# A change to a kernel

A Trainium2 kernel in Tile. Each change is traced through the code before it is run; then its result is given, and at the end why.

## The inputs

From the reference program:

~~~python
D_MODEL = 1024
BATCH = 1
SEQ = 256
DEPTH = 2
GRID_W = 64
CTX_LEN = 256
EPS = 1e-6
N_MOD = 6
SSD_HEADS = 16
SSD_HEAD_DIM = 64
SSD_INNER = SSD_HEADS * SSD_HEAD_DIM
SSD_GROUPS = 4
SSD_STATE = 128
SSD_CONV = 5
SSD_CHUNK = 128
SSD_BC = SSD_GROUPS * SSD_STATE
SSD_CONV_DIM = SSD_INNER + 2 * SSD_BC
SSD_STATE_COLS = SSD_CONV_DIM + 2 * SSD_HEADS
CF_CH = 1024
CF_KERNEL = 31
AB_IN = SSD_INNER + SSD_STATE_COLS + 2 * CF_CH
AB_OUT = SSD_INNER + CF_CH
HG_HEADS = 8
HG_DK = 128
HG_DV = D_MODEL // HG_HEADS
HG_KEY = HG_HEADS * HG_DK
HG_VAL = HG_HEADS * HG_DV
HG_CHUNK = 64
HG_IN = HG_KEY + 2 * HG_VAL + 2 * HG_KEY
N_EXPERTS = 16
N_EXPERT_GROUPS = 4
EXPERTS_PER_GROUP = N_EXPERTS // N_EXPERT_GROUPS
TOP_K = 2
D_EXPERT = 512
N_EVEN = (DEPTH + 1) // 2
N_ODD = DEPTH // 2
kernel_name = "hybrid_ssd_conformer_hgrn2_moe_dit"
~~~

The reference program's inputs, by name, type and shape:

~~~text
x: float32 [1, 256, 1024]
c: float32 [1, 1024]
ctx: float32 [1, 256, 1024]
c_ctx: float32 [1024]
mod_w: float32 [2, 1024, 6144]
mod_b: float32 [2, 6144]
norm_mix_g: float32 [2, 1024]
norm_ffn_g: float32 [2, 1024]
router_w: float32 [1024, 16]
router_b: float32 [16]
moe_w_gate: float32 [2, 16, 1024, 512]
moe_w_up: float32 [2, 16, 1024, 512]
moe_w_down: float32 [2, 16, 512, 1024]
ab_w_in: float32 [1, 1024, 5152]
ssd_conv_w: float32 [1, 5, 2048]
ssd_conv_b: float32 [1, 2048]
ssd_dt_bias: float32 [1, 2, 16]
ssd_a_log: float32 [1, 2, 16]
ssd_d: float32 [1, 16]
ssd_norm_g: float32 [1, 1024]
cf_dw_w: float32 [1, 31, 1024]
cf_dw_b: float32 [1, 1024]
cf_ln_g: float32 [1, 1024]
cf_ln_b: float32 [1, 1024]
ab_w_out: float32 [1, 2048, 1024]
hg_w_in: float32 [1, 1024, 5120]
hg_lb: float32 [2, 1024]
hg_norm_g: float32 [1, 128]
hg_w_out: float32 [1, 1024, 1024]
final_norm_g: float32 [1024]
~~~

## The kernel

This version passes the check below. Parts that the changes do not touch are left out, as marked.

~~~python
from contextlib import ExitStack
import concourse.bass as bass
import concourse.tile as tile
from concourse import mybir
F32 = mybir.dt.float32
BF16 = mybir.dt.bfloat16
F32R = mybir.dt.float32r
I32 = mybir.dt.int32
AF = mybir.ActivationFunctionType
ALU = mybir.AluOpType
AX = mybir.AxisListType
PSUM = bass.MemoryType.PSUM
DRAM = bass.MemoryType.DRAM
D = 1024
EPS = 1e-6
NH = 16
HP = 64
NEXP = 16
def bc(ap, shape):
    return ap.to_broadcast(shape)
# ... lines 21 to 25 left out
        self.tiles = {}
        self.loaded = 0
        self.rings = []
        self.held = False
# ... lines 30 to 34 left out
    def ring(self, tiles, last=None):
        self.rings.append((list(tiles), len(self.plan) if last is None else self.index[last] + 1))
        self.fill()
    def hold(self, held, fence=None):
        self.held, self.fence = held, fence
        self.fill()
    def until(self, key=None, fence=None):
        self.limit = 1 << 30 if key is None else self.index[key] + 1
        self.fence = fence
        self.fill()
# ... lines 45 to 62 left out
    def get(self, key):
        return self.tiles[key][0]
    def done(self, key):
        _, r, t = self.tiles.pop(key)
        r.append(t)
        self.fill()
def build(tc, I, out, dbg=None, stop=None, marks=None):
    nc = tc.nc
    ctx = ExitStack()
    def mark(label):
        if marks is not None:
            marks.append((label, int(nc.get_next_instruction_name()[2:])))
    PE, DV, SC, GP, SY = nc.tensor, nc.vector, nc.scalar, nc.gpsimd, nc.sync
# ... lines 76 to 79 left out
    def mm(o, l, r, start=True, stop=True):
        PE.matmul(o, l, r, start=start, stop=stop, skip_group_check=True)
    const = ctx.enter_context(tc.tile_pool(name="const", bufs=1))
    ringp = ctx.enter_context(tc.tile_pool(name="ringp", bufs=1))
    wp = ctx.enter_context(tc.tile_pool(name="wp", bufs=2))
    dram = ctx.enter_context(tc.tile_pool(name="dram", bufs=1, space=DRAM))
# ... lines 86 to 88 left out
    def ps_accn(i):
        return ps.tile([128, 512], F32, name=f"acc{i}", tag=f"acc{i}", bufs=1)
    def ps_acc():
        nacc[0] += 1
        return ps_accn(nacc[0] % 4)
    def ps_tr():
        return ps.tile([128, 512], F32, name="tr", tag="tr", bufs=2)
    def ps_y(shape=(128, 512)):
        return ps.tile(list(shape), F32, name="y", tag="y", bufs=2)
    live, pend = [], []
# ... lines 99 to 123 left out
        def done(self):
            self.free = True
# ... lines 126 to 159 left out
    TMP = Slots((lambda: wp.tile([128, 512], F32, name="tmp", tag="tmp", bufs=2), 2))
    S = Stream(nc)
# ... lines 162 to 168 left out
        for kh in range(2):
# ... lines 170 to 206 left out
        for hf in range(2):
# ... lines 208 to 212 left out
    moe_last = [("d", l, NEXP - 1, 1) for l in range(2)]
    def plan_hb(b):
        for kh in range(2):
            S.add(("hb", b, kh), rows(hw_in, 512 * kh, 4, 512 * b, 512))
    for hb in range(2):
# ... lines 218 to 225 left out
    for kh in range(2):
        plan_mod(1, 10 + kh)
        for hf in range(2):
            S.add(("ho", hf, kh), rows(hw_out, 512 * kh, 4, 512 * hf, 512))
    plan_moe(1)
    wbase = ctx.enter_context(tc.tile_pool(name="wbase", bufs=1))
    stack_m = ExitStack()
    mid = stack_m.enter_context(tc.tile_pool(name="mid", bufs=1))
# ... lines 234 to 242 left out
    S.ring([ringp.tile([128, 2048], F32, name=f"wring{i}") for i in range(3)])
# ... lines 244 to 251 left out
    def load_rows(name, ap, eng):
        n = ap.shape[0]
        where[name] = pos[0]
        o = 0
        while o < n:
            g, r = divmod(pos[0], 128)
            m = min(n - o, 128 - r)
            eng.dma_start(prow[r:r + m, g, :], ap[o:o + m])
            o += m
            pos[0] += m
    def chunks(ap):
        if len(ap.shape) == 1:
            return ap.rearrange("(k p) -> k p", p=128)
        return ap.rearrange("l (k p) -> (l k) p", p=128)
    jp = tmpc.tile([128, 128], I32, name="jp")
    GP.iota(jp, pattern=[[1, 128]], base=0, channel_multiplier=-1)
# ... lines 268 to 270 left out
    load_rows("cf_w", chunks(I["cf_dw_w"][0]), GP)
    load_rows("cf_b", chunks(I["cf_dw_b"][0]), GP)
    load_rows("cf_lng", chunks(I["cf_ln_g"][0]), GP)
    load_rows("cf_lnb", chunks(I["cf_ln_b"][0]), GP)
    load_rows("sc_w", chunks(I["ssd_conv_w"][0]), GP)
# ... lines 276 to 281 stand in the diff
    dtb = const.tile([32, 1], F32, name="dtb")
    GP.dma_start(dtb, I["ssd_dt_bias"][0].rearrange("d (h o) -> (d h) o", o=1))
    def bcast_load(name, ap, n, eng=GP):
        t = const.tile([128, n], F32, name=name)
        eng.dma_start(t, bass.AP(tensor=ap.tensor, offset=ap.offset, ap=[[0, 128], [1, n]]))
# ... lines 287 to 295 left out
        DV.tensor_scalar(t, jp, 0.0, None, op0=op)
        return t
    ident = mask("ident", ALU.is_equal)
# ... lines 299 to 319 left out
    def par(name, i=0, n=1):
        o = where[name] + i
        return pcolf[:, o:o + n]
    modc = [const.tile([128, 48, 2], F32, name=f"modc{l}") for l in range(2)]
# ... lines 324 to 336 left out
        acc = ps_acc()
        for kh in range(2):
# ... lines 339 to 348 left out
    def mod_gain(dst, l, v, gname, k0=0, n=8):
# ... lines 350 to 352 left out
        for _ in row_bcast_steps(dst, col):
            pass
    def row_bcast_steps(dst, col):
        for hf in range(2):
# ... lines 357 to 367 left out
    class Pieces:
        def __init__(self):
            self.lst, self.ready, self.n, self.pos, self.held, self.bufs = [], {}, 0, 0, [], []
        def buffers(self, units, end=None):
            self.bufs.append(([(u[:, 0:1024], u[:, 1024:2048]) for u in units], end))
        def ahead(self):
            while self.n < len(self.lst):
                f = self.lst[self.n]
                r = next((r for r, end in self.bufs if r and (end is None or self.n < end)), None)
                key = getattr(f, "key", None)
# ... lines 378 to 386 left out
        def next(self, keep=False):
            if not keep:
                self.release()
            self.ahead()
            v, r, b = self.ready.pop(self.pos)
            self.pos += 1
            self.held.append((r, b))
# ... lines 394 to 400 stand in the diff
            if w.shape[1] == 8:
                v = w[:, :, 128 * i:128 * i + 128]
# ... lines 403 to 408 left out
        f.key = key
        return f
    mark("norm")
    def unit(pool, name, dt=F32):
        return pool.tile([128, 2048], dt, name=name, tag=name, bufs=1)
    def quarter(u, i):
        return u[i // 4][:, 512 * (i % 4):512 * (i % 4) + 512]
    um = [unit(mid, f"um{i}") for i in range(7)]
# ... lines 417 to 422 left out
    for t in range(4):
        ss = const.tile([128, 1], F32, name="ss", tag="ss", bufs=4)
        SC.activation(wp.tile([128, D], BF16, name="sqd", tag="tmp", bufs=2), xld[t], AF.Square, accum_out=ss)
        r = rstd_of(ss, D, "rst")
        DV.tensor_scalar(xld[t], xld[t], r, None, op0=ALU.mult)
# ... lines 428 to 431 left out
    def to_channels(p, k, gain, shift, hi, lo):
        tmp = wp.tile([128, 512], F32, name="tmp", tag="tmp", bufs=2)
# ... lines 434 to 439 left out
    for hf in range(2):
# ... lines 441 to 462 left out
    def cm_gemm(acc, w, hh, hl, n=512, c0=0, step=lambda us: None):
# ... lines 464 to 476 left out
        return bass.AP(tensor=a.tensor, offset=a.offset, ap=[list(a.ap[0]), [79, 4], [1, 64]])
    US = Slots((lambda: eap.tile([128, UL], F32, name="u", tag="u", bufs=NU), NU))
    CA = Slots((lambda: eap.tile([128, 572], F32, name="ca", tag="ca", bufs=2), 2))
    SGS = Slots((lambda: eap.tile([128, 512], F32, name="sg", tag="sg", bufs=2), 2))
# ... lines 481 to 489 left out
        sg = sgs.ap
# ... lines 491 to 525 left out
        acc = ACC.main()
        cm_gemm(acc.ap, next_piece(), hh, hl, step=bg)
        pend.append(lambda: sink(acc))
    mods_done = set()
    def mod_task(l, b, slots=ACC):
        acc = slots.main()
        for kh in range(2):
# ... lines 533 to 571 left out
        for _ in range(3):
# ... lines 573 to 612 left out
        for hf in range(2):
            for kh in range(2):
                lst += [piece(("o", part, hf, kh), i, i == 1) for i in range(2)]
    def moe_pieces(l):
        def down(e):
            return [("d", l, e, hf) for hf in range(2)]
        n0 = len(lst)
        keys = []
        for e in range(NEXP):
            keys += [(n, l, e, kh) for n in "gu" for kh in range(2)] + (down(e - 1) if e else [])
        for key in keys + down(NEXP - 1):
# ... lines 624 to 630 stand in the diff
        lst += blk(4 + hb, (GP if hb else DV, GP)) + blk(6 + hb)
        lst += [piece(("hq", j), i, i == 1) for j in (2 * hb, 2 * hb + 1) for i in range(2)]
# ... lines 633 to 639 stand in the diff
    lbc = const.tile([128, 5, 8], F32, name="lbc")
    def lower_bounds():
        h0, h1 = par("hg_lb", 0, 8), par("hg_lb", 8, 8)
        DV.tensor_tensor(lbc[:, 0], h0, h1, op=ALU.max)
        DV.tensor_tensor(lbc[:, 1], h0, lbc[:, 0], op=ALU.subtract)
# ... lines 645 to 671 left out
        SC.activation(e, e, AF.Exp, scale=-1.0)
        yield
        DV.tensor_scalar(mx, xdt, 0.0, None, op0=ALU.max)
        DV.tensor_scalar(zz, e, 2.0, None, op0=ALU.add)
        DV.reciprocal(zz, zz)
        DV.tensor_tensor(zz, zz, e, op=ALU.mult)
        DV.tensor_tensor(z2, zz, zz, op=ALU.mult)
# ... lines 679 to 682 left out
        DV.scalar_tensor_tensor(rr, rr, 1.0, zz, op0=ALU.add, op1=ALU.mult)
# ... lines 684 to 709 left out
    def stile(name, shape, bufs=1, dt=F32):
        return sp.tile(list(shape), dt, name=name, tag=name, bufs=bufs)
    def heads(x):
        return x.rearrange("p c (b q) -> p (c b) q", q=64)
    def hb(x, d, t, h0=0, n=16):
# ... lines 715 to 717 left out
    XD, SEG, SCS = slots("xd", [128, 4, 64], 8), slots("seg", [128, 4, 128], 2), slots("sc", [128, 4, 128], 4)
# ... lines 719 to 728 left out
        for name, d, t, src in (("b1", 1, 1, None), ("f0", 0, 0, None), ("f1", 0, 1, "f0"), ("b0", 1, 0, "b1"),
                                ("b3", 1, 3, "b0"), ("f2", 0, 2, "f1")):
# ... lines 731 to 795 left out
        sg = yield from SEG.take()
        SC.activation(sg.ap.rearrange("p h l -> p (h l)"), p.ap, AF.Exp)
        p.done()
        while t not in CB:
# ... lines 800 to 887 left out
    og = sto_.enter_context(tc.tile_pool(name="og", bufs=1))
    uo = [unit(og, f"uo{i}", F32R if i < 4 else F32) for i in range(5)]
    oh, ol = ([quarter(uo, 8 * j + c) for c in range(8)] for j in range(2))
# ... lines 891 to 905 left out
        SC.activation(oh[i], sz, AF.Copy, scale=par("ssd_g", i))
# ... lines 907 to 926 left out
        cm_task(lambda acc, i=i: begin(z_gate(i, acc)))
# ... lines 928 to 933 left out
    xp = ctx.enter_context(tc.tile_pool(name="xp", bufs=1, side="right"))
    X = xp.tile([128, 4, D], F32, name="X")
# ... lines 936 to 938 left out
    DV.tensor_reduce(esel, ident.rearrange("p (j i) -> p i j", i=32)[:, 0:16, :], axis=AX.X, op=ALU.add)
    rb2 = xp.tile([128, 2, 16], F32, name="rb2")
    ssq = xp.tile([128, 4, 2], F32, name="ssq")
    rs = xp.tile([128, 4], F32, name="rs")
    epsc = xp.tile([128, 2], F32, name="epsc")
# ... lines 944 to 949 stand in the diff
    LT = Slots()
    LT.kinds = SZ.kinds + YQ.kinds
# ... lines 952 to 958 stand in the diff
        GP.memset(wrg, 0.0)
        for i in sorted(set(streams)):
            DV.tensor_tensor(wrg[:, :, i, 0:16], wr, bc(A4[l][:, :, i:i + 1], [128, 8, 16]), op=ALU.mult)
# ... lines 962 to 970 left out
    def router_pair(X, streams, xg, pr, hf):
        ts, i = (2 * pr, 2 * pr + 1), streams[2 * pr]
        sl, last = slice(512 * hf, 512 * hf + 512), 2 * pr + 2 == len(streams)
# ... lines 974 to 1013 left out
        if hf:
# ... lines 1015 to 1020 left out
            for j, t in enumerate(ts):
                mm(RT["l"].ap[:, 16 * t:16 * t + 16], x.ap[:, 128 * j:128 * j + 128], esel)
            x.done()
            if not last:
# ... lines 1025 to 1031 stand in the diff
        if c < D:
            SC.activation(v[:, c:], v[:, c:], AF.Copy, scale=rs[:, t:t + 1])
# ... lines 1034 to 1040 stand in the diff
    DV.memset(lsel, 0.0)
    for j in range(4):
        DV.memset(lsel[32 * j:32 * j + 1, :], 1.0)
# ... lines 1044 to 1055 left out
        while None in co:
# ... lines 1057 to 1064 left out
        SC.activation(mus.ap, pb.ap, AF.Copy, scale=1.0 / D)
# ... lines 1066 to 1110 left out
    def until(f):
        n = 0
        while not f():
            step()
            n += 1
            assert n < 500
    def tm_block(lhs, nt, sink, parts=1):
        accs, pieces = {}, []
        for s in range(parts):
            ts = range(nt // parts * s, nt // parts * (s + 1))
            accs.update((t, ACC.main()) for t in ts)
            for j in range(4):
# ... lines 1123 to 1135 left out
                if s:
                    P.release(1)
                    P.ahead()
    begin(rows_m2())
    begin(layer_norm())
    for part in (0, 1):
# ... lines 1142 to 1148 stand in the diff
                m = m2r[1 if t < 2 else 0]
                x = OT.now()
                if part:
                    DV.tensor_tensor(x.ap, acc.ap, m[:, sl], op=ALU.mult)
# ... lines 1153 to 1181 left out
    BIG = 1024.0
# ... lines 1183 to 1185 left out
    iot = const.tile([128, 96], F32, name="iot")
    GP.iota(iot, pattern=[[1, 96]], base=1, channel_multiplier=0, allow_small_or_imprecise_dtypes=True)
    tokf = const.tile([128, 2, 4], F32, name="tokf")
    for i in range(2):
        GP.iota(tokf[:, i], pattern=[[256 >> i, 4]], base=-int(BIG), channel_multiplier=2 >> i,
                allow_small_or_imprecise_dtypes=True)
    def beats(dst, v):
        def upper(d):
            DV.tensor_tensor(dst[:, :, d:d + 5 * (3 - d) + 1:5], v[:, :, 0:4 - d], v[:, :, d:4], op=ALU.is_ge)
        def lower(d):
            DV.tensor_tensor(dst[:, :, 4 * d:4 * d + 5 * (3 - d) + 1:5], v[:, :, d:4], v[:, :, 0:4 - d], op=ALU.is_gt)
        for d in (1, 2, 3):
            upper(d)
        for d in (1, 2, 3):
# ... lines 1200 to 1234 stand in the diff
        RT["l"].done()
        for i in sorted(set(streams)):
            t0, n = streams.index(i), streams.count(i)
            DV.tensor_tensor(sco[:, t0:t0 + n], sco[:, t0:t0 + n], bc(rb2[:, i:i + 1], [128, n, 16]), op=ALU.add)
# ... lines 1239 to 1246 left out
        wn, o2, q = (mt(n, [128, nt, 16]) for n in ("wn", "o2", "q"))
        oo = mt("oo", [128, nt, 16], dt=BF16)
        DV.tensor_reduce(gs.rearrange("p t g -> p (t g)"), pr, axis=AX.X, op=ALU.max)
        beats(bt, sel4)
        beats(vb, gs)
        wins_of(wn.rearrange("p t e -> p (t e)"), bt.bitcast(F32))
        wins_of(gw.rearrange("p t g -> p (t g)"), vb)
        DV.tensor_scalar(gw, gw, 3.0, None, op0=ALU.is_equal)
# ... lines 1255 to 1279 stand in the diff
            oh = mt("oneh", [128, nt, CAP], dt=F32R)
            DV.tensor_tensor(oh, bc(iot[:, None, 0:CAP], [128, nt, CAP]), bc(rank, [128, nt, CAP]), op=ALU.is_equal)
            yield
            yield
            p = ps_tr()
            for t in range(nt):
                mm(p[0:CAP, 0:4], oh[:, t], col[:, t], t == 0, t == nt - 1)
# ... lines 1287 to 1295 stand in the diff
                                  in_offset=bass.IndirectOffsetOnAxis(ap=ig[:, :1], axis=0),
                                  bounds_check=T - 1, oob_is_err=False)
        def scatter(y, ir):
            n = GP.indirect_dma_start(out=yD[:, :], out_offset=bass.IndirectOffsetOnAxis(ap=ir[:, :1], axis=0),
                                      in_=y, in_offset=None, bounds_check=2 * T - 1, oob_is_err=False)
# ... lines 1301 to 1303 left out
        IR = {}
        live = []
# ... lines 1306 to 1312 left out
        def stage_a(e):
            for r in slots(rv[:, :, 0:1, e].bitcast(F32), rv[:, :, 1:5, e]):
                if r is None:
                    yield
            ir, ig, ws = r
            IR[e] = (ir, ws)
            yield
            gather(xg[e % 2], ig)
            yield
# ... lines 1322 to 1326 left out
        def stage_b(e):
            hi, lo = (x.rearrange("p (k l) -> p k l", k=8) for x in xh[2 * (e % 2):2 * (e % 2) + 2])
            XT[e] = (hi, lo)
            pp = []
            for hf in range(2):
                p = ps_tr()
                for c in range(4):
                    k = 4 * hf + c
                    PE.transpose(p[:, CAP * c:CAP * c + CAP], xg[e % 2][:, 128 * k:128 * k + 128], ident[0:CAP, 0:CAP])
                yield
                split(p, hi, lo, slice(4 * hf, 4 * hf + 4))
            yield
        def gemm3(acc, lhs, k0, nk, last):
            for j in range(nk // 2):
                wh, wl = next_piece()
                for q in range(2):
                    k = k0 + 2 * j + q
                    a, b = lhs(k)
                    mm(acc[0:CAP], a, wh[:, q], k == 0, False)
                    mm(acc[0:CAP], a, wl[:, q], False, False)
                    mm(acc[0:CAP], b, wh[:, q], False, k == last)
# ... lines 1348 to 1356 stand in the diff
            SC.activation(s, ag[0:CAP], AF.Silu)
            DV.tensor_tensor(s, s, au[0:CAP], op=ALU.mult)
            for _ in range(5 if e < NEXP - 1 else 1):
                yield
            p = ps_tr()
            for c in range(4):
                PE.transpose(p[:, CAP * c:CAP * c + CAP], s[:, 128 * c:128 * c + 128], ident[0:CAP, 0:CAP])
            yield
            hi, lo = (x.rearrange("p (k l) -> p k l", k=4) for x in ah[2 * (e % 2):2 * (e % 2) + 2])
            split(p, hi, lo, slice(0, 4))
            HT[e] = (hi, lo)
            yield
# ... lines 1369 to 1378 left out
        def down(e):
            hi, lo = HT.pop(e)
            o = mt("yo", [CAP, D], 2)
            ir, ws = IR.pop(e)
# ... lines 1383 to 1389 left out
        def rows_m5():
            for i in sorted(set(streams)):
                for hf in range(2):
                    p = ps_tr()
                    for c in range(4):
                        k = 40 + 4 * hf + c
                        PE.transpose(p[:, 128 * c:128 * c + 128], bc(modc[l][:, k, i:i + 1], [128, 128]), ident)
# ... lines 1397 to 1411 stand in the diff
        run_all()
        begin(stage_a(1))
# ... lines 1414 to 1420 stand in the diff
            hi, lo = XT.pop(e)
            ag, au = ps_acc(), ps_acc()
            lhs = lambda k: (hi[:, k], lo[:, k])
            for _ in gemm3(ag, lhs, 0, 8, 7):
                pass
# ... lines 1426 to 1430 left out
            begin(stage_d(e, ag, au))
            if e:
                for _ in down(e - 1):
                    pass
        run_all()
# ... lines 1436 to 1443 stand in the diff
        nw = [0]
        most = nc.values_load(cnti[0:1, 0:1], min_val=0, max_val=T)
        with tc.If(most > CAP):
            rvD = dram.tile([128, nt * 5, 16], F32, name=f"rvD{l}")
            SY.dma_start(rvD[:, :, :], rv.bitcast(F32).rearrange("p t i e -> p (t i) e"))
            with tc.For_i(0, NEXP, 1) as e:
                col, colr = mt("col", [128, nt, 5]), mt("colr", [128, nt, 4], dt=F32R)
                SY.dma_start(col.rearrange("p t (i o) -> p (t i) o", o=1), rvD[:, :, bass.ds(e, 1)])
                DV.tensor_copy(colr, col[:, :, 1:5])
                def weights(w, r0, n, c0, wd):
                    nw[0] += 1
                    t = ow[nw[0] % 2]
                    src = I[w][l][bass.ds(e, 1), r0:r0 + 128 * n, c0:c0 + wd]
                    SY.dma_start(t, src.rearrange("o (k p) c -> p (o k) c", p=128))
                    return t
                for b in range(1, NB):
# ... lines 1460 to 1469 left out
                    gu = []
# ... lines 1471 to 1495 left out
    def combine(units, yD, X, streams):
        yt = []
        for t in range(len(streams)):
            y = units[t].rearrange("p (k d) -> p k d", k=2)
            SY.dma_start(y, yD[256 * t:256 * t + 256, :].rearrange("(p k) d -> p k d", k=2))
            yt.append(y)
        S.until()
        for t, y in enumerate(yt):
            a, b = slice(0, 640), slice(640, D)
            GP.tensor_tensor(y[:, 0, b], y[:, 0, b], y[:, 1, b], op=ALU.add)
            DV.tensor_tensor(y[:, 0, a], y[:, 0, a], y[:, 1, a], op=ALU.add)
            DV.tensor_tensor(y[:, 0, a], y[:, 0, a], RT["g", streams[t]][:, a], op=ALU.mult)
            DV.tensor_tensor(y[:, 0, b], y[:, 0, b], RT["g", streams[t]][:, b], op=ALU.mult)
            yield
            DV.tensor_tensor(X[:, t], X[:, t], y[:, 0], op=ALU.add)
            yield y[:, 0]
    def root(x):
        ss, r = (const.tile([128, 1], F32, name=n, tag=n, bufs=4) for n in ("ss", "rt"))
        SC.activation(wp.tile([128, D], BF16, name="sqd", tag="tmp", bufs=2), x, AF.Square, accum_out=ss)
        SC.activation(r, ss, AF.Sqrt, scale=1.0 / D, bias=epsc[:, 0:1])
        return r
    stg = ExitStack()
    hp = stg.enter_context(tc.tile_pool(name="hp", bufs=1, side="right"))
    masks = hp.tile([128, 904], F32, name="masks", tag="masks", bufs=1)
# ... lines 1520 to 1543 left out
    def mods_beside():
        for b in range(8, 9):
            mod_task(1, b)
        for _ in range(4):
# ... lines 1548 to 1554 stand in the diff
    stack_m.close()
    mark("norm1")
    hw = stg.enter_context(tc.tile_pool(name="hw", bufs=1))
    def hwt(name, shape, bufs=1, dt=F32):
        return hw.tile(list(shape), dt, name=name, tag=name, bufs=bufs)
    def fl(x):
        return x.rearrange("p h d -> p (h d)")
    hu = [unit(hw, f"hu{i}") for i in range(8)]
# ... lines 1563 to 1567 left out
    hc = stg.enter_context(tc.tile_pool(name="hc", bufs=1, side="right"))
# ... lines 1569 to 1573 left out
    def half_in(s):
        gain, shift = A1[1], modc[1][:, 0:8, :]
        i = 1 - s
        for kk in range(4):
# ... lines 1578 to 1583 left out
            tmp = wp.tile([128, 512], F32, name="tmp", tag="tmp", bufs=2)
# ... lines 1585 to 1642 left out
        pc = []
# ... lines 1644 to 1748 left out
        c0, c1 = (0, 1) if d == 0 else (1, 0)
# ... lines 1750 to 1762 left out
        pk = yield from k_transposed(a)
# ... lines 1764 to 1782 left out
        pk = yield from k_transposed(b)
# ... lines 1784 to 1810 left out
    def readout(hb):
        while (hb, 1, 0) not in odone or (hb, 1, 1) not in odone:
            yield
        ss = hwt("ss8", [128, 2, 4], 2)
# ... lines 1815 to 1836 left out
        for _ in range(3):
            yield
        pp = []
        for i in range(3):
# ... lines 1841 to 1846 left out
            if i:
                for j in range(2):
# ... lines 1849 to 1851 left out
                    lv = tail["otl"][:, k].rearrange("p (r c) -> p c r", r=4)
                    SC.activation(hv, pv, AF.Copy)
                    DV.tensor_tensor(lv, pv, hv.bitcast(F32), op=ALU.subtract)
# ... lines 1855 to 1861 stand in the diff
    for t in range(4):
        next(cb)
# ... lines 1864 to 1879 left out
    for hb in range(2):
# ... lines 1881 to 1933 left out
    S.ring([hc.tile([128, 2048], F32, name=f"hr{i}", tag=f"hc{i}", bufs=1) for i in "hl"], last=moe_last[1])
    mod_task(1, 9)
    for hf in range(2):
        g = [FS.main() for _ in range(2)]
        def raw(a, acc, g=g, hf=hf):
# ... lines 1939 to 1953 left out
    tw = stw.enter_context(tc.tile_pool(name="tw", bufs=1, side="right"))
    hwt2 = lambda name, shape, bufs=1, dt=F32: tw.tile(list(shape), dt, name=name, tag=name, bufs=bufs)
    mark("out1")
    xg_hu = [hu[3][:, D * t:D * t + D] for t in range(2)]
# ... lines 1958 to 1964 left out
    def out_add(hf, a):
        sl = slice(512 * hf, 512 * hf + 512)
        tmp = quarter(hu, 9 + a)
# ... lines 1968 to 1977 left out
    for kh in range(2):
        mod_task(1, 10 + kh, PS)
        P.ahead()
# ... lines 1981 to 1987 stand in the diff
                for a in range(2):
                    for q in range(2):
                        k = 4 * kh + 2 * i + q
# ... lines 1991 to 1994 left out
                    if kh and i:
                        pend.append(lambda hf=hf, a=a: out_add(hf, a))
# ... lines 1997 to 2003 stand in the diff
    if stop == "mix1":
# ... lines 2005 to 2029 stand in the diff
        "moe_w_gate", "moe_w_up", "moe_w_down", "ab_w_in", "ssd_conv_w", "ssd_conv_b", "ssd_dt_bias",
        "ssd_a_log", "ssd_d", "ssd_norm_g", "cf_dw_w", "cf_dw_b", "cf_ln_g", "cf_ln_b", "ab_w_out",
        "hg_w_in", "hg_lb", "hg_norm_g", "hg_w_out", "final_norm_g"]
_OUTS = [((1, 256, 1024), "float32")]
def kernel(**inputs):
# ... lines 2035 to 2045 left out
    shape, dtype = _OUTS[0]
# ... lines 2047 to 2051 left out
~~~

## The check

Each version is built for the chip and then run in the instruction-level simulator with its race detector on. The run must end, and the outputs must be finite and agree with the reference within bounds. A version can fail by a data race, a semaphore race, a deadlock, NaN or inf, wrong values, a read of memory that it has not written, or a refusal by the build. The simulator fills memory that was never written with NaN and refuses most reads of bytes that still belong to an earlier tile. Tile gives a tile its slot at its first write; tiles of one tag take their slots in the order in which the code first writes them, while other ready work may be reordered; a deadlock over slots is found when the kernel is built.

## Change 1, to the kernel above

~~~diff
--- before.py
+++ after.py
@@ -276,6 +276,7 @@
     load_rows("sc_b", chunks(I["ssd_conv_b"][0]), GP)
     load_rows("ssd_g", chunks(I["ssd_norm_g"][0]), GP)
     load_rows("hg_lb", chunks(I["hg_lb"]), GP)
+    load_rows("fin_g", chunks(I["final_norm_g"]), GP)
     npar = pos[0]
     wdt = const.tile([128, 8, 32], F32, name="wdt")
     GP.dma_start(wdt, rows(w_in, 0, 8, DT0, 32))
@@ -394,7 +395,7 @@
             return v
     P = Pieces()
     next_piece = P.next
-    P.buffers([wbase.tile([128, 2048], F32R, name=f"wb{i}") for i in range(2)])
+    P.buffers([wbase.tile([128, 2048], F32R, name=f"wb{i}", tag=f"wb{i}", bufs=1) for i in range(2)])
     def piece(key, i, last, **kw):
         def f(buf):
             w = S.get(key)
@@ -624,7 +625,7 @@
             for i in range(2):
                 lst.append(piece(key, i, i == 1, eng=GP if (len(lst) - n0) % 4 == 3 else DV))
         return len(lst)
-    moe_end = [moe_pieces(0)]
+    moe_end = moe_pieces(0)
     def blk(b, engs=(GP, GP)):
         return [piece(("hb", b, kh), i, i == 1, eng=engs[i]) for kh in range(2) for i in range(2)]
     for hb in range(2):
@@ -633,7 +634,6 @@
         lst += blk(8 + hb)
     lst += blk(2) + blk(3)
     lst += [piece(("ho", hf, kh), i, i == 1, eng=(GP, DV)[i]) for kh in range(2) for hf in range(2) for i in range(2)]
-    moe_end.append(moe_pieces(1))
     dtT = e1.tile([32, 512], F32, name="dtT")
     sm5 = mid.tile([128, 5, 2, 4, 16], F32, name="sm5", tag="sm5", bufs=1)
     dt, la, eac, dte_, dec = (sm5[:, i] for i in range(5))
@@ -944,6 +944,7 @@
     DV.memset(epsc, EPS)
     rrp = ctx.enter_context(tc.tile_pool(name="rr", bufs=1, side="right"))
     rows_g, rows_s = (rrp.tile([128, 2 * D], F32, name=f"rows_{n}") for n in "gs")
+    hD = dram.tile([512, D], F32, name="hD")
     RT = {(n, i): x[:, D * i:D * i + D] for n, x in (("g", rows_g), ("s", rows_s)) for i in range(2)}
     xg_um = [um[6 - 3 * (t // 2)][:, D * (t % 2):D * (t % 2) + D] for t in range(4)]
     uc = [unit(mid, f"um{i}", F32R) for i in (0, 1, 2, 5)]
@@ -952,7 +953,6 @@
     ANY = Slots()
     ANY.kinds = ACC.kinds + TRS.kinds
     def router_pre(l, streams, pool):
-        RT["hD"] = dram.tile([512 >> l, D], F32, name=f"hD{l}")
         RT.pop("rows", None)
         wrg = RT["w"] = pool.tile([128, 8, 2, 32], F32, name="wrg")
         RT["sqd"] = pool.tile([128, 512], BF16, name="sqd")
@@ -1025,7 +1025,7 @@
                 while "rows" not in RT:
                     yield
                 for j, t in enumerate(ts):
-                    moe_row(xg, t, i, D - D * j)
+                    moe_row_out(xg, t, i, D - D * j)
                 S.ring([um[6]], last=moe_last[0])
     def moe_row(xg, t, i, c):
         v, s_ = xg[t], RT["s", i]
@@ -1034,7 +1034,9 @@
             GP.tensor_tensor(v[:, c:], v[:, c:], s_[:, c:], op=ALU.add)
         if c:
             DV.scalar_tensor_tensor(v[:, 0:c], v[:, 0:c], rs[:, t:t + 1], s_[:, 0:c], op0=ALU.mult, op1=ALU.add)
-        SY.dma_start(RT["hD"][128 * t:128 * t + 128, :], v)
+    def moe_row_out(xg, t, i, c):
+        moe_row(xg, t, i, c)
+        SY.dma_start(hD[128 * t:128 * t + 128, :], xg[t])
     stack_o = ExitStack()
     op_ = stack_o.enter_context(tc.tile_pool(name="op", bufs=1, side="right"))
     lsel = const.tile([128, 128], F32, name="lsel")
@@ -1142,7 +1144,7 @@
         o_h, o_l = ((oh, ol), (fh, fl_))[part]
         if part:
             until(lambda: len(fl_) == 8)
-            P.buffers([unit(og, "uo4", F32R), unit(mid, "um4", F32R)], end=moe_end[0])
+            P.buffers([unit(og, "uo4", F32R), unit(mid, "um4", F32R)], end=moe_end)
         for hf in range(2):
             sl = slice(512 * hf, 512 * hf + 512)
             def add(t, acc, part=part, hf=hf, sl=sl):
@@ -1200,35 +1202,9 @@
             lower(d)
     def wins_of(dst, b):
         DV.tensor_reduce(dst, b.rearrange("p n (j i) -> p (n j) i", i=4), axis=AX.X, op=ALU.add)
-    def moe(l, X, streams, mem, beside=None, then=None):
+    def route(streams, mt, bt, rv, vb, rows, ps_small):
         nt = len(streams)
-        T = 128 * nt
-        CAP = 96 if nt == 4 else 64
-        NB = -(-T // CAP)
-        mark(f"rout{l}")
-        hD = RT["hD"]
-        yD = dram.tile([2 * T, D], F32, name=f"yD{l}")
-        st = ExitStack()
-        mp = st.enter_context(tc.tile_pool(name=f"mp{l}", bufs=1, side="right"))
-        def mt(name, shape, bufs=1, dt=F32):
-            return mp.tile(list(shape), dt, name=name, tag=name, bufs=bufs)
-        bt, rv = mem.get("small") or (mt("bt", [128, 64 * nt], dt=F32R), mt("rv", [128, 80 * nt], dt=F32R))
         bt = bt.rearrange("p (a b) -> p a b", b=16)
-        rv = rv.rearrange("p (t i e) -> p t i e", t=nt, i=5)
-        vb = mt("vb", [128, nt, 16])
-        GP.memset(vb, 0.0)
-        GP.tensor_copy(bt.rearrange("p (q n) b -> p q n b", q=4), bc(vb[:, None], [128, 4, nt, 16]))
-        for t in range(nt):
-            GP.tensor_copy(rv[:, t, 2, :], bc(tokf[:, 1, t:t + 1], [128, 16]))
-        xg = [mem["xg"][0:CAP, D * i:D * i + D] for i in range(2)]
-        hs = mem["rows"]
-        moe_row(hs, nt - 2, streams[-1], D)
-        moe_row(hs, nt - 1, streams[-1], 512 if nt == 2 else 0)
-        if nt > 2:
-            S.hold(False)
-            S.ring([rows_s], last=("hb", 4, 1))
-            S.hold(True)
-            S.until(moe_last[l])
         e16 = lambda x: x.rearrange("p (t e) -> p t e", e=16)
         sco, sel = mt("sco", [128, nt, 16]), mt("sel", [128, nt, 16])
         DV.tensor_tensor(sco, e16(RT["l"].ap[:, 0:16 * nt]), bc(rs[:, 0:nt, None], [128, nt, 16]), op=ALU.mult)
@@ -1255,25 +1231,63 @@
         og = bc(gw.rearrange("p t g -> p (t g)")[:, :, None], [128, 4 * nt, 4])
         f4 = lambda x: x.rearrange("p t (g j) -> p (t g) j", j=4)
         DV.scalar_tensor_tensor(f4(oo), f4(wn), 2.0, og, op0=ALU.is_ge, op1=ALU.mult)
-        pk = ps_acc()
+        pk = ps_small()
         fl = lambda x: x.rearrange("p t e -> p (t e)")
         mm(pk[:, 0:16 * nt], mSUb, fl(oo), True, False)
         for t in range(nt - 1):
             n = nt - 1 - t
             mm(pk[:, 16 * (t + 1):16 * nt], onesb, fl(oo)[:, 0:16 * n], False, t == nt - 2)
-        pc = ps_acc()
+        pc = ps_small()
         for t in range(nt):
             mm(pc[:, 0:16], onesb, oo[:, t], t == 0, t == nt - 1)
         DV.tensor_tensor(q, sco, oo, op=ALU.mult)
         wt = mt("wt", [128, nt])
         DV.tensor_reduce(wt, q, axis=AX.X, op=ALU.add)
-        DV.scalar_tensor_tensor(f4(o2), f4(wn), 2.0, og, op0=ALU.is_equal, op1=ALU.mult)
+        if rows:
+            DV.scalar_tensor_tensor(f4(o2), f4(wn), 2.0, og, op0=ALU.is_equal, op1=ALU.mult)
         DV.reciprocal(wt, wt)
-        DV.tensor_tensor(rv[:, :, 1, :], o2, bc(tokf[:, 0, 0:nt, None], [128, nt, 16]), op=ALU.add)
+        if rows:
+            DV.tensor_tensor(rv[:, :, 4, :], o2, bc(tokf[:, 0, 0:nt, None], [128, nt, 16]), op=ALU.add)
         DV.tensor_tensor(q, q, bc(wt[:, :, None], [128, nt, 16]), op=ALU.mult)
-        DV.tensor_copy(rv[:, :, 3, :], q)
-        DV.tensor_tensor(rv[:, :, 4, :], q, rv[:, :, 3, :].bitcast(F32), op=ALU.subtract)
+        DV.tensor_copy(rv[:, :, 2, :], q)
+        DV.tensor_tensor(rv[:, :, 3, :], q, rv[:, :, 2, :].bitcast(F32), op=ALU.subtract)
         DV.scalar_tensor_tensor(rv[:, :, 0, :], e16(pk[:, 0:16 * nt]), 1.0, oo, op0=ALU.add, op1=ALU.mult)
+        return pc
+    def routing_tiles(nt, mt, bt, rv):
+        vb = mt("vb", [128, nt, 16])
+        GP.memset(vb, 0.0)
+        GP.tensor_copy(bt.rearrange("p (q n b) -> p q n b", q=4, b=16), bc(vb[:, None], [128, 4, nt, 16]))
+        for t in range(nt):
+            GP.tensor_copy(rv[:, t, 1, :], bc(tokf[:, 1, t:t + 1], [128, 16]))
+        return vb
+    def largest(mt, pc):
+        cnt, cnti = mt("cnt", [128, 1]), mt("cnti", [128, 1], dt=I32)
+        DV.tensor_reduce(cnt, pc[:, 0:16], axis=AX.X, op=ALU.max)
+        DV.tensor_copy(cnti, cnt)
+        return cnti
+    def moe(l, X, streams, mem, beside, then):
+        nt = len(streams)
+        T = 128 * nt
+        CAP = 96
+        NB = -(-T // CAP)
+        mark(f"rout{l}")
+        yD = dram.tile([2 * T, D], F32, name=f"yD{l}")
+        st = ExitStack()
+        mp = st.enter_context(tc.tile_pool(name=f"mp{l}", bufs=1, side="right"))
+        def mt(name, shape, bufs=1, dt=F32):
+            return mp.tile(list(shape), dt, name=name, tag=name, bufs=bufs)
+        bt, rv = mem["small"]
+        rv = rv.rearrange("p (t i e) -> p t i e", t=nt, i=5)
+        vb = routing_tiles(nt, mt, bt, rv)
+        xg = [mem["xg"][0:CAP, D * i:D * i + D] for i in range(2)]
+        hs = mem["rows"]
+        moe_row_out(hs, nt - 2, streams[-1], D)
+        moe_row_out(hs, nt - 1, streams[-1], 0)
+        S.hold(False)
+        S.ring([rows_s], last=("hb", 4, 1))
+        S.hold(True)
+        S.until(moe_last[l])
+        pc = route(streams, mt, bt, rv, vb, True, ps_acc)
         mark(f"exp{l}")
         scat = []
         def slots(rank, col):
@@ -1287,9 +1301,9 @@
             yield
             ir, ig = mt("ir", [CAP, 1], 6, I32), mt("ig", [CAP, 1], 4, I32)
             ws = mt("ws", [CAP, 1], 6)
-            DV.tensor_scalar(ig, p[0:CAP, 1:2], BIG, None, op0=ALU.add)
-            DV.tensor_scalar(ir, p[0:CAP, 0:1], BIG, None, op0=ALU.add)
-            DV.tensor_reduce(ws, p[0:CAP, 2:4], axis=AX.X, op=ALU.add)
+            DV.tensor_scalar(ig, p[0:CAP, 0:1], BIG, None, op0=ALU.add)
+            DV.tensor_scalar(ir, p[0:CAP, 3:4], BIG, None, op0=ALU.add)
+            DV.tensor_reduce(ws, p[0:CAP, 1:3], axis=AX.X, op=ALU.add)
             yield ir, ig, ws
         def gather(x, ig):
             GP.indirect_dma_start(out=x, out_offset=None, in_=hD[:, :],
@@ -1348,9 +1362,9 @@
                 step()
                 yield
         HT = {}
-        ah = list(mem["ah"]) + [mt(f"ah{i}", [128, 4 * CAP], dt=F32R) for i in range(4 - len(mem["ah"]))]
+        ah = list(mem["ah"]) + [mt(f"ah{i}", [128, 4 * CAP], dt=F32R) for i in range(2)]
         def sgt():
-            return mem["sg"][0:CAP] if "sg" in mem else mt("sg", [CAP, 512])
+            return mt("sg", [CAP, 512])
         def stage_d(e, ag, au):
             yield
             s = sgt()
@@ -1397,15 +1411,11 @@
                     SC.activation(RT["g", i][:, 512 * hf:512 * hf + 512], p, AF.Copy)
                     yield
                     yield
-        cnt = mt("cnt", [128, 1])
-        cnti = mt("cnti", [128, 1], dt=I32)
         begin(stage_a(0))
         run_all()
         S.hold(False, lambda t: GP.memset(t[:, 0:1], 0.0))
         S.ring(mem["ring"](), last=moe_last[l])
-        DV.tensor_reduce(cnt, pc[:, 0:16], axis=AX.X, op=ALU.max)
-        DV.tensor_copy(cnti, cnt)
-        P.buffers(mem["mw"], end=moe_end[l])
+        cnti = largest(mt, pc)
         P.ahead()
         xh = mem["xh"]()
         begin(stage_b(0))
@@ -1414,7 +1424,7 @@
         run_all()
         begin(stage_a(2))
         for e in range(NEXP):
-            if beside and e == NEXP - 5:
+            if e == NEXP - 5:
                 begin(beside())
             if e == NEXP - 3:
                 begin(rows_m5())
@@ -1436,8 +1446,7 @@
         for _ in down(NEXP - 1):
             pass
         run_all()
-        if then:
-            then()
+        then()
         P.release()
         mark(f"comb{l}")
         ow = [u.rearrange("p (k c) -> p k c", k=4) for u in mem["ow"][0:2]]
@@ -1548,7 +1557,7 @@
             step()
     S.ring([rows_g], last=("u", 0, NEXP - 5, 1))
     sm = mid.tile([128, 640], F32R, name="sm", tag="sm5", bufs=1)
-    yD = moe(0, X, [1, 1, 0, 0], {"until": {13: ("mod", 1, 8, 1)}, "mw": [], "xg": um[3], "rows": xg_um, "ow": uo[0:4], "ring": lambda: [unit(mid, f"um{i}") for i in range(2)],
+    yD = moe(0, X, [1, 1, 0, 0], {"until": {13: ("mod", 1, 8, 1)}, "xg": um[3], "rows": xg_um, "ow": uo[0:4], "ring": lambda: [unit(mid, f"um{i}") for i in range(2)],
                                   "small": (sm[:, 0:256], sm[:, 256:576]), "ah": [u[:, 1536:1920] for u in uc[2:4]],
                                   "xh": lambda: [u[:, 768 * i:768 * i + 768] for u in uc[2:4] for i in range(2)]}, hg_consts, mods_beside)
     sto_.close()
@@ -1855,7 +1864,7 @@
                 pp[i - 1].done()
             yield
         tail["t", hb] = True
-    P.buffers([unit(hw, f"hu{i}", F32R) for i in (8, 9)], end=moe_end[0] + 4)
+    P.buffers([unit(hw, f"hu{i}", F32R) for i in (8, 9)], end=moe_end + 4)
     SC.activation(epsc[:, 1:2], epsc[:, 0:1], AF.Sqrt)
     cb = combine(hu[0:4], yD, X, [1, 1, 0, 0])
     r = []
@@ -1981,7 +1990,7 @@
         until(lambda: ("t", kh) in tail)
         if kh:
             rest_hu()
-            S.ring(hu[9:], last=moe_last[1])
+            S.ring([unit(hw, f"hu{i}") for i in range(2)] + hu[9:], last=moe_last[1])
         for hf in range(2):
             for i in range(2):
                 wh, wl = next_piece()
@@ -1997,7 +2006,6 @@
                 step()
                 rest_hu()
     drain()
-    S.hold(True)
     P.release()
     stw.close()
     dump("Xmix1", X[:, 2:4])
@@ -2005,25 +2013,234 @@
         stg.close()
         ctx.close()
         return
-    S.ring([rows_g], last=("u", 1, NEXP - 5, 1))
-    yD = moe(1, X[:, 2:4], [0, 0], {"until": {}, "mw": [unit(hw, f"hu{i}", F32R) for i in range(2)], "sg": hp.tile([128, 904], F32, name="sg1", tag="masks", bufs=1)[:, 0:512], "ring": lambda: [rows_s], "xg": hu[3], "rows": xg_hu,
-                                    "ow": hu[4:8], "ah": [],
-                                    "xh": lambda: (lambda u: [quarter(u, i) for i in range(4)])([unit(hw, "hu2", F32R)])})
-    fg = RT["g", 1]
-    GP.dma_start(fg, bass.AP(tensor=I["final_norm_g"].tensor, offset=I["final_norm_g"].offset, ap=[[0, 128], [1, D]]))
+    T, CAP = 256, 64
+    mark("rout1")
+    st = ExitStack()
+    mp = st.enter_context(tc.tile_pool(name="mp1", bufs=1, side="right"))
+    def mt(name, shape, bufs=1, dt=F32):
+        return mp.tile(list(shape), dt, name=name, tag=name, bufs=bufs)
+    XL = X[:, 2:4]
+    bt, rv = mt("bt", [128, 128], dt=F32R), mt("rv", [128, 2, 4, 16], dt=F32R)
+    vb = routing_tiles(2, mt, bt, rv)
+    S.ring([rows_g], last=moe_last[1])
+    for t in range(2):
+        moe_row(xg_hu, t, 0, D if t else 512)
+    S.ring([rows_s] + [unit(wbase, f"wb{i}") for i in range(2)], last=moe_last[1])
+    res = [[ps_accn(2 * t + hf) for hf in range(2)] for t in range(2)]
+    pc = route([0, 0], mt, bt, rv, vb, False, ps_tr)
+    for t in range(2):
+        for hf in range(2):
+            mm(res[t][hf], ident, XL[:, t, 512 * hf:512 * hf + 512], True, False)
+    mark("exp1")
+    h = [xg_hu[t].rearrange("p (k c) -> p k c", k=8) for t in range(2)]
+    mk = hp.tile([128, 904], F32, name="mk", tag="masks", bufs=1)
+    gh, itok = mk[:, 0:512], mk[:, 512:512 + T]
+    GP.iota(itok, pattern=[[1, T]], base=0, channel_multiplier=0, allow_small_or_imprecise_dtypes=True)
+    fg = [wp.tile([128, 512], F32, name="fg", tag="tmp", bufs=2) for _ in range(2)]
+    xy = unit(hw, "hu2")
+    n_xy = [0, 0]
+    cnti = largest(mt, pc)
+    live1 = []
+    def begin1(g):
+        live1.append(g)
+        next(g, None)
+    def step1():
+        for g in list(live1):
+            if next(g, live1) is live1:
+                live1.remove(g)
+    def run1():
+        while live1:
+            step1()
+    def slots1(rank, col):
+        oh = mt("oneh", [128, 2, 2, CAP], 3, F32R)
+        DV.tensor_tensor(oh, bc(iot[:, None, None, 0:CAP], [128, 2, 2, CAP]), bc(rank[:, :, :, None], [128, 2, 2, CAP]),
+                         op=ALU.is_equal)
+        yield
+        p = ps_tr()
+        for t in range(2):
+            mm(p[:, 0:4], oh[:, t].rearrange("p c l -> p (c l)"), col[:, t], t == 0, t == 1)
+        yield
+        tw = mt("tw", [128, 2], 6)
+        DV.tensor_scalar(tw[:, 0:1], p[:, 1:2], BIG, None, op0=ALU.add)
+        DV.tensor_reduce(tw[:, 1:2], p[:, 2:4], axis=AX.X, op=ALU.add)
+        yield oh, tw
+    def places(tw):
+        back = mt("back", [128, T], 2)
+        DV.tensor_scalar(back, itok, tw[:, 0:1], tw[:, 1:2], op0=ALU.is_equal, op1=ALU.mult)
+        return back
+    def gather1(oh):
+        n_xy[0] += 1
+        x = quarter([xy], n_xy[0] % 2).rearrange("p (k l) -> p k l", k=8)
+        p = ps_tr()
+        for k in range(8):
+            for t in range(2):
+                mm(p[:, CAP * k:CAP * k + CAP], h[t][:, k], oh[:, t, 0].bitcast(F32), k == 0 and t == 0, t == 1)
+            if k == 3:
+                yield
+        yield
+        SC.activation(x.rearrange("p k l -> p (k l)"), p, AF.Copy)
+        yield x
+    def hidden_half(acc, x, w, kh, o):
+        for k in range(4):
+            for c in range(2):
+                mm(acc[CAP * c:CAP * c + CAP, o:o + 256], x[:, 4 * kh + k], w[:, k, 256 * c:256 * c + 256],
+                   kh == 0 and k == 0, kh == 1 and k == 3)
+            if k % 2:
+                yield
+    def hidden(acc):
+        s_ = mt("sg", [128, 256], 2)
+        SC.activation(s_, acc[:, 0:256], AF.Silu)
+        DV.tensor_tensor(s_, s_, acc[:, 256:512], op=ALU.mult)
+        yield
+        yield
+        p = ps_tr()
+        for j in range(2):
+            PE.transpose(p[:, 128 * j:128 * j + 128], s_[:, 128 * j:128 * j + 128], ident)
+        yield
+        a = mt("hT", [128, 2, 2, CAP], 2)
+        SC.activation(a.rearrange("p j c l -> p (j c l)"), p[:, 0:256], AF.Copy)
+        yield a
+    def down1(a, w):
+        y = ps_tr()
+        for k in range(4):
+            for hf in range(2):
+                mm(y[CAP * hf:CAP * hf + CAP], a[:, k % 2, k // 2], w[hf][:, k], k == 0, k == 3)
+            if k % 2:
+                yield
+        yield
+        n_xy[1] += 1
+        o = quarter([xy], 2 + n_xy[1] % 2)
+        DV.tensor_tensor(o, y, gh, op=ALU.mult)
+        yield o
+    def add1(o, back, last):
+        for t in range(2):
+            for hf in range(2):
+                sl = slice(CAP * hf, CAP * hf + CAP)
+                mm(res[t][hf], back[sl, 128 * t:128 * t + 128], o[sl], False, last)
+    OH, TW, XT1, HT1 = {}, {}, {}, {}
+    def value(g, put):
+        for v in g:
+            if v is None:
+                yield
+            else:
+                put(v)
+    def stage_a(e):
+        yield from value(slots1(rv[:, :, 0:1, e].bitcast(F32), rv[:, :, :, e]),
+                         lambda v: (OH.update({e: v[0]}), TW.update({e: v[1]})))
+    def stage_b(e):
+        yield from value(gather1(OH.pop(e)), lambda v: XT1.update({e: v}))
+    def stage_d(e, acc):
+        yield
+        yield from value(hidden(acc), lambda v: HT1.update({e: v}))
+    def stage_e(e, a):
+        back = places(TW.pop(e))
+        keys = [("d", 1, e, hf) for hf in range(2)]
+        g = down1(a, [S.get(k) for k in keys])
+        n = 0
+        for v in g:
+            n += 1
+            if n == 3:
+                for k in keys:
+                    S.done(k)
+            if v is None:
+                yield
+        for _ in range(2 if e < NEXP - 1 else 0):
+            yield
+        add1(v, back, e == NEXP - 1)
+    def rows_on(dst, col):
+        for hf in range(2):
+            p = ps_tr()
+            for c in range(4):
+                PE.transpose(p[:, 128 * c:128 * c + 128], bc(col(4 * hf + c), [128, 128]), ident)
+            yield
+            dst(hf, p)
+            yield
+    begin1(stage_a(0))
+    run1()
+    begin1(stage_b(0))
+    begin1(stage_a(1))
+    run1()
+    begin1(rows_on(lambda hf, p: SC.activation(gh[CAP * hf:CAP * hf + CAP], p[CAP * hf:CAP * hf + CAP], AF.Copy),
+                   lambda c: modc[1][:, 40 + c, 0:1]))
+    begin1(stage_a(2))
+    for e in range(NEXP):
+        if e == 8:
+            begin1(rows_on(lambda hf, p: SC.activation(fg[hf], p, AF.Copy),
+                           lambda c: par("fin_g", c)))
+        while e not in XT1:
+            step1()
+        x, acc = XT1.pop(e), ps_y()
+        for i, n in enumerate("gu"):
+            for kh in range(2):
+                key = (n, 1, e, kh)
+                for _ in hidden_half(acc, x, S.get(key), kh, 256 * i):
+                    step1()
+                S.done(key)
+                if i and not kh and e + 1 < NEXP:
+                    begin1(stage_b(e + 1))
+                if i and kh and e + 3 < NEXP:
+                    begin1(stage_a(e + 3))
+        begin1(stage_d(e, acc))
+        if e:
+            while e - 1 not in HT1:
+                step1()
+            begin1(stage_e(e - 1, HT1.pop(e - 1)))
+            for _ in range(3):
+                step1()
+    while NEXP - 1 not in HT1:
+        step1()
+    SC.activation(epsc[:, 1:2], epsc[:, 0:1], AF.Sqrt)
+    begin1(stage_e(NEXP - 1, HT1.pop(NEXP - 1)))
+    run1()
     mark("comb1")
-    cb = combine(hu[4:6], yD, X[:, 2:4], [0, 0])
-    r, o = [], []
-    for t in range(3):
-        if t < 2:
-            next(cb)
-        if t:
-            DV.reciprocal(r[t - 1], r[t - 1])
-            DV.scalar_tensor_tensor(o[t - 1], X[:, 1 + t], r[t - 1], fg, op0=ALU.mult, op1=ALU.mult)
-            SY.dma_start(out[0, 128 * t - 128:128 * t, :], o[t - 1])
-        if t < 2:
-            o.append(next(cb))
-            r.append(root(X[:, 2 + t]))
+    ow = [hu[4 + i].rearrange("p (k c) -> p k c", k=4) for i in range(2)]
+    nw = [0]
+    most = nc.values_load(cnti[0:1, 0:1], min_val=0, max_val=T)
+    with tc.If(most > CAP):
+        rvD = dram.tile([128, 8, 16], F32, name="rvD1")
+        SY.dma_start(rvD[:, :, :], rv.bitcast(F32).rearrange("p t i e -> p (t i) e"))
+        with tc.For_i(0, NEXP, 1) as e:
+            col, colr = mt("col", [128, 2, 4]), mt("colr", [128, 2, 4], dt=F32R)
+            SY.dma_start(col.rearrange("p t (i o) -> p (t i) o", o=1), rvD[:, :, bass.ds(e, 1)])
+            DV.tensor_copy(colr, col)
+            def weights(w, r0, c0):
+                nw[0] += 1
+                t = ow[nw[0] % 2]
+                src = I[w][1][bass.ds(e, 1), r0:r0 + 512, c0:c0 + 512]
+                SY.dma_start(t, src.rearrange("o (k p) c -> p (o k) c", p=128))
+                return t
+            for b in range(1, T // CAP):
+                DV.tensor_scalar(col[:, :, 0], col[:, :, 0], -float(CAP), None, op0=ALU.add)
+                *_, (oh, tw) = slots1(col[:, :, 0:1], colr)
+                back = places(tw)
+                *_, x = gather1(oh)
+                acc = ps_y()
+                for i, w in enumerate(("moe_w_gate", "moe_w_up")):
+                    for kh in range(2):
+                        for _ in hidden_half(acc, x, weights(w, 512 * kh, 0), kh, 256 * i):
+                            pass
+                *_, a = hidden(acc)
+                *_, o = down1(a, [weights("moe_w_down", 0, 512 * hf) for hf in range(2)])
+                add1(o, back, True)
+    ss, r = mt("fss", [128, 2, 2]), mt("fr", [128, 2])
+    junk = mt("junk", [128, 512], dt=BF16)
+    for t in range(2):
+        for hf in range(2):
+            SC.activation(junk, res[t][hf], AF.Square, accum_out=ss[:, t, hf:hf + 1])
+    for t in range(2):
+        DV.tensor_scalar(r[:, t:t + 1], ss[:, t, 0:1], 1.0 / D, EPS, op0=ALU.mult, op1=ALU.add)
+        SC.activation(r[:, t:t + 1], ss[:, t, 1:2], AF.Sqrt, scale=1.0 / D, bias=r[:, t:t + 1])
+        DV.reciprocal(r[:, t:t + 1], r[:, t:t + 1])
+        for hf in range(2):
+            sl = slice(512 * hf, 512 * hf + 512)
+            o = XL[:, t, sl]
+            if hf:
+                SC.activation(o, res[t][hf], AF.Copy, scale=r[:, t:t + 1])
+                GP.tensor_tensor(o, o, fg[hf], op=ALU.mult)
+            else:
+                DV.scalar_tensor_tensor(o, res[t][hf], r[:, t:t + 1], fg[hf], op0=ALU.mult, op1=ALU.mult)
+            (SC if hf else SY).dma_start(out[0, 128 * t:128 * t + 128, sl], o)
+    st.close()
     stg.close()
     ctx.close()
 _INS = ["x", "c", "ctx", "c_ctx", "mod_w", "mod_b", "norm_mix_g", "norm_ffn_g", "router_w", "router_b",
~~~

### Trace

1. Hunks in order.
- `load_rows("fin_g", ...)`: 8 more rows in `prow`; `pos`, `npar` grow.
- `wb0/wb1` get tags, `bufs=1`.
- `moe_end` becomes a scalar; layer-1 MoE pieces leave `lst`.
- One DRAM `hD` [512, D] replaces `RT["hD"]`; `moe_row` loses its store, `moe_row_out` adds it.
- `moe` splits into `route`, `routing_tiles`, `largest`; `rv` columns become 0 rank, 1 token, 2/3 weight hi/lo, 4 row.
- `slots` reads `p` columns in the new order; `ah`, `sgt`, `beside`, `then` are simplified.
- Layer-1 ring gains new `hu0`, `hu1` tiles; `S.hold(True)` is removed.
- New layer-1 MoE: PSUM `acc0..3` as `res`, `tr`, `y`; `mk` on tag `masks`, `fg` on tag `tmp`, `xy` on `hu2`; ring on `rows_g`, `rows_s`, `wb0/1`; If/For_i; final norm.

2. Layer 0 column order. `slots` gets `rv[:, :, 1:5, e]`, so `p` columns are token, hi, lo, row. The new lines read `ig` from `0:1`, `ir` from `3:4`, `ws` from `1:3`. These agree. The overflow loop copies `col[:, :, 1:5]` and stays consistent. `bt` is [128, 256]; q=4, b=16 gives n=4=nt. `len(mem["ah"])` is 2, so `range(2)` is the old count. `"mw"` was empty for layer 0.

3. `hD`. Layer 0 writes 4 × 128 rows before the gather, as before. Layer 1 calls `moe_row` and no longer reads `hD`. `moe_row(xg_hu, t, 0, D if t else 512)` swaps the old split (t=0 had D). For c=512 both halves are covered, for c=D the DVE line covers all.

4. `fin_g`. Does `prow` have room for 8 more rows? Its allocation and the transpose into `pcolf` are left out.

5. Layer-1 routing shapes. `bt` [128, 128] gives n=2. `rv` has four columns, and `rows=False` skips column 4. `o2` is allocated in `route` and then neither written nor read; it gets no slot without a write. Column 1 is written by `routing_tiles`, columns 2, 3, 0 by `route`, so all four are written before `rv[:, :, :, e]` is read. `pk` and `pc` take the two `tr` slots. `pk` is last read by the `rv[:, :, 0, :]` line, `pc` by `largest`. Both precede `begin1(stage_a(0))` in the code, so the third `tr` tile finds a slot.

6. `res` banks. `ps_accn(0..3)` are written by `mm(res[t][hf], ident, XL...)` after `route`. `RT["l"]` may sit on an `acc` tag, but its last read (`sco`) comes earlier in the code than those writes. Each `res` owns a bank, starts with `start=True`, and is added to by `add1` with `start=False`. No other start touches those banks.

7. `slots1`. `oh` is [128, 2, 2, 64], the one-hot doubled over c, so `p[:, 0:4]` has slot l on partitions l and 64+l. `tokf[:, 1]` is p + 128t − 1024, so adding `BIG` restores the token. An empty slot sums to 0, gives 1024, matches no `itok` in 0..255, and `back` is 0. Both matmul operands are F32R.

8. `gather1`: eight column groups in one bank. Only k=0, t=0 starts. The Trainium skill, "PSUM — Partial Sum Buffer", states that a start clears the bits of the whole bank on the quadrants written, and that later groups on disjoint columns overwrite where bits are clear. M=128 covers four quadrants. k=1, t=0 overwrites columns 64..127 and t=1 adds; k=7 ends at column 512. Sound.

9. `hidden_half` on `acc = ps_y()`. The flag is `kh == 0 and k == 0` for both c and both `o`. c=0 writes partitions 0..63, c=1 writes 64..127, which are separate quadrants. Gate (o=0) runs kh=0, kh=1 to completion. Up (o=256) then starts and clears the gate's bits, but not its data. Does the gate accumulate again? No, `"gu"` is the outer loop. `hidden` reads both halves afterwards. Hidden index: partition half c, column j holds 256c + j. After the transpose, `a[:, j, c]` holds channels 256c + 128j + p. `down1` uses `a[:, k % 2, k // 2]`, which is channel block k. This matches `w[hf][:, k]`.

10. `down1` and `gh`. `y[64hf:64hf+64]` holds output columns 512hf.., started at k=0 per half. `gh[64hf:...]` is copied from broadcast rows of `modc` 40+4hf+c, so `col(4*hf+c)` is the right index. The prologue `rows_on` is begun before the e loop. It needs four advances, and expert 0 supplies eight steps, well before `stage_e(0)` reads `gh`.

11. `add1`: do two row tiles meet in one bank? For hf=0 the operands `back[0:64]`, `o[0:64]` start at partition 0, K=64. For hf=1 they start at partition 64. The same page warns that TensorE writes from different row tiles into one bank collide. The order is res[0][0] (row 0), res[0][1] (row 64), res[1][0], res[1][1]. Each bank gets one fixed row tile for all experts, and the banks differ. The seeding matmul is a full K=128 one. `hidden_half` and `down1` use column tiles only, K=128. No collision arises.

12. `tr` slots in steady state, two buffers. Each generator writes its `p`, yields one to three times, then emits the reader. Could three be open, with PE waiting on a reader queued behind PE work? For expert e: `stage_b(e+1)` begins after u/kh0 and opens P1. The two u/kh1 steps finish its matmuls and reach the yield. `stage_a(e+3)` begins with DVE only, and `stage_d(e)` makes its first yield. `stage_e(e-1)` opens Y at begin. Step 1 emits P1's copy first, then `stage_a` opens P2: Y and P2 are open. Step 2 reads P2. Step 3 reads Y (`n == 3` fell in step 2, after all eight matmuls, so `S.done` is safe), and `stage_d` reaches its second yield. The next step opens the transpose tile. The allocation order is P1, Y, P2, PT. P2 reuses P1's slot after its copy. At e=8 `rows_on` opens a tile at begin and alternates with PT: both are read one step later. No cycle appears.

13. SBUF rotations. `oneh` has 3 buffers: oh(e+3) is written after `stage_b(e+1)` has read oh(e+1), leaving e+2 and e+3 live. `tw` has 6: e−1..e+3 is five. `xy` quarters 0/1 alternate: x(e+1) is written while x(e) is in the other quarter. `o` alternates in quarters 2/3. `fg` takes both `tmp` slots from e=8; the final norm uses `junk`, not `tmp`, so nothing else asks for them.

14. The weight stream. `S.get` is a plain dictionary lookup, so a key must be loaded by then. Use order is g, u of e, then d of e−1; the most held at once is the two d keys plus one. The rings hold at least `hu0`, `hu1`, `rows_s`, `wb0`, `wb1`. `plan_moe` and `fill` are left out. New `hu0/hu1` tiles wait for the release of the old ones; their last readers are left out. `rows_s` joins the ring after both `moe_row` reads in code order. `wb` tiles are retagged after `P.release()`.

15. Overflow block. It runs when an expert exceeds 64 tokens of a mean 32. `col` is [128, 2, 4], matching `rvD` (t i)=8. Column 0 drops by 64 per b; unselected rank 0 goes negative and never matches. `add1(..., True)` adds after an earlier stop, and the PSUM page says the last flag leaves bits set. Both `moe_w_down` loads use different `ow` tiles. `res` stays live across the If.

16. Final norm. `r = sqrt(ss1/D + (ss0/D + EPS))` is right. In the lines that write `o`, DVE reads `res[t][0]` and ACT reads `res[t][1]`, different banks; each DVE instruction has one PSUM input. GpSimd touches only `o` and `fg` in SBUF. `XL` is overwritten after the seeding matmuls have read it.

17. No printed line gives a certain fault. Open points are `prow` capacity, ring slot release and space, all in left-out lines. The riskiest new access is `add1`'s row-tiled accumulation into `res`, closed by `res = [[ps_accn(2 * t + hf) ...`, one bank per row tile. The forecast is a pass.

Verdict before the run: it passes the check (chance of passing: 57 in 100).

### Result

The version passed the check.

## Why change 1 passed

A near version deadlocked:

~~~text
DeadlockException: Deadlock detected!
Tile back_9616 (needed by I-9617, InstTensorScalarPtr from kernel.py::2067) is waiting for a slot of tag 'back' (without tag= or offset=, a tile's tag is its name) of pool 'mp1' (bufs=3); all of that tag's slots are held by back_9489, back_9517, back_9547.
If the tiles on a line above must be live at the same time, raise bufs= for their tag or give some of them another tag.
  line 2260, in kernel: with _tile.TileContext(nc) as tc:
~~~

From that version to this one:

~~~diff
--- before.py
+++ after.py
@@ -2061,10 +2061,12 @@
             mm(p[:, 0:4], oh[:, t].rearrange("p c l -> p (c l)"), col[:, t], t == 0, t == 1)
         yield
-        tw = mt("tw", [128, 2], 3)
+        tw = mt("tw", [128, 2], 6)
         DV.tensor_scalar(tw[:, 0:1], p[:, 1:2], BIG, None, op0=ALU.add)
         DV.tensor_reduce(tw[:, 1:2], p[:, 2:4], axis=AX.X, op=ALU.add)
-        back = mt("back", [128, T], 3)
+        yield oh, tw
+    def places(tw):
+        back = mt("back", [128, T], 2)
         DV.tensor_scalar(back, itok, tw[:, 0:1], tw[:, 1:2], op0=ALU.is_equal, op1=ALU.mult)
-        yield oh, back
+        return back
     def gather1(oh):
         n_xy[0] += 1
@@ -2116,5 +2118,5 @@
                 sl = slice(CAP * hf, CAP * hf + CAP)
                 mm(res[t][hf], back[sl, 128 * t:128 * t + 128], o[sl], False, last)
-    OH, BACK, XT1, HT1 = {}, {}, {}, {}
+    OH, TW, XT1, HT1 = {}, {}, {}, {}
     def value(g, put):
         for v in g:
@@ -2124,5 +2126,6 @@
                 put(v)
     def stage_a(e):
-        yield from value(slots1(rv[:, :, 0:1, e].bitcast(F32), rv[:, :, :, e]), lambda v: OH.update({e: v[0]}) or BACK.update({e: v[1]}))
+        yield from value(slots1(rv[:, :, 0:1, e].bitcast(F32), rv[:, :, :, e]),
+                         lambda v: (OH.update({e: v[0]}), TW.update({e: v[1]})))
     def stage_b(e):
         yield from value(gather1(OH.pop(e)), lambda v: XT1.update({e: v}))
@@ -2131,4 +2134,5 @@
         yield from value(hidden(acc), lambda v: HT1.update({e: v}))
     def stage_e(e, a):
+        back = places(TW.pop(e))
         keys = [("d", 1, e, hf) for hf in range(2)]
         g = down1(a, [S.get(k) for k in keys])
@@ -2143,5 +2147,5 @@
         for _ in range(2 if e < NEXP - 1 else 0):
             yield
-        add1(v, BACK.pop(e), e == NEXP - 1)
+        add1(v, back, e == NEXP - 1)
     def rows_on(dst, col):
         for hf in range(2):
@@ -2208,5 +2212,6 @@
             for b in range(1, T // CAP):
                 DV.tensor_scalar(col[:, :, 0], col[:, :, 0], -float(CAP), None, op0=ALU.add)
-                *_, (oh, back) = slots1(col[:, :, 0:1], colr)
+                *_, (oh, tw) = slots1(col[:, :, 0:1], colr)
+                back = places(tw)
                 *_, x = gather1(oh)
                 acc = ps_y()
~~~

The layer-1 MoE is a software pipeline, and the easiest place to break it is the slot count of tiles that pass between stages. `begin1(stage_a(e + 3))` runs three experts ahead, while expert e−1 is finished only by `begin1(stage_e(e - 1, HT1.pop(e - 1)))`.

In the near version `slots1` wrote `back` with `mt("back", [128, T], 3)` inside `stage_a`. Experts 0, 1 and 2 took the three slots. `stage_a(3)` begins at e=0 and writes the fourth on DVE, ahead of the DVE line `DV.tensor_tensor(o, y, gh, op=ALU.mult)` that `add1` for expert 0 needs before a slot is freed. The message states the rule: `back_9616` waits while `back_9489`, `back_9517` and `back_9547` hold every slot, likely experts 3 and 0 to 2. The build found this, so no program existed.

Here `back = places(TW.pop(e))` writes `back` at the start of `stage_e`. While there is an expert e+1, `add1` for expert e−1 is emitted in its gate steps, before the next `places`; at the end `places` for expert 15 comes before `add1` for expert 14, which makes two live tiles, so two slots suffice. Only `tw` crosses the whole pipeline. At most four are unread at once: `stage_a(e + 3)` writes its tile in the second step after `places` has read expert e−1. `mt("tw", [128, 2], 6)` covers that; the near version had 3. Behaviour on a chip is not run.

The trace in hindsight. Step 13 decided it by checking rotations against the pipeline depth, but it never counted `back`, the tag of the near version's deadlock, and step 17 ranked `add1`'s banks as riskiest.

Step 12 is false in "Step 1 emits P1's copy first": the first u/kh1 step finishes P1's matmuls and the second emits the copy, before Y opens. It is also false on PT: `stage_d` reaches its second yield in step 1, and PT opens in step 3, when `stage_d` passes its third yield, not in "the next step".

Step 13's "e−1..e+3 is five" is false: four, since tw(e+3) is written after `places` reads tw(e−1).

Step 14's "the two d keys plus one" is false: two, since `S.done` returns both d keys in the second of the three steps, before the next gate key is taken. Steps 4, 6 and 14 rested on left-out lines. The pass settles `prow` room, ring slot release and space for the checker only.

To carry over. When a change pipelines stages several experts apart, count for each tag the tiles live between the stage that first writes one and the stage that last reads it, and compare that count with `bufs`. Include every tile handed between stages.
